# A change to a kernel

A Trainium2 kernel in raw Bass. Each change is traced through the code before it is run; then its result is given, and at the end why.

## The inputs

From the reference program:

~~~python
D_MODEL = 1024
BATCH = 1
SEQ = 512
DEPTH = 1
PLE_DIM = 256
D_MIX = D_MODEL
W_GRP = D_MIX // 4
N_HEADS_GRP = 4
HEAD_DIM = W_GRP // N_HEADS_GRP
GMLP_CHUNK = 128
RGLRU_CONV = 4
RGLRU_C = 8.0
HGRN_CHUNK = 64
POOL_WINDOWS = (2, 4, 8, 16)
D_FF = 2816
FFN_CONV = 3
EPS = 1e-6
COLS_A = 2 * W_GRP
COLS_B = 2 * W_GRP
COLS_C = 4 * W_GRP
COLS_D = W_GRP
OFF_B = COLS_A
OFF_C = OFF_B + COLS_B
OFF_D = OFF_C + COLS_C
D_PROJ = OFF_D + COLS_D
DEPTH_2 = 2
HEAD_DIM_2 = 64
ATTN_Q_HEADS = 8
ATTN_KV_HEADS = 2
ATTN_GROUP = ATTN_Q_HEADS // ATTN_KV_HEADS
ATTN_WIDTH = ATTN_Q_HEADS * HEAD_DIM_2
ATTN_KV_WIDTH = ATTN_KV_HEADS * HEAD_DIM_2
WINDOW = 128
ATTN_BLOCK = 128
RWKV_HEADS = 8
RWKV_WIDTH = RWKV_HEADS * HEAD_DIM_2
DECAY_LORA = 64
ICLR_LORA = 64
GATE_LORA = 128
RWKV_SIZES = (RWKV_WIDTH, RWKV_WIDTH, RWKV_WIDTH, DECAY_LORA, ICLR_LORA, GATE_LORA)
RWKV_COLS = sum(RWKV_SIZES)
RWKV_LN_EPS = 64e-5
RET_HEADS = 8
RET_WIDTH = RET_HEADS * HEAD_DIM_2
RET_CHUNK = 128
def setup_inputs(seed=0):
    out = dict(first_inputs(seed))
    for name, value in second_inputs(seed + 1).items():
        if name != "x":
            out[name + "_2"] = value
    return out
def setup_inputs(seed=0):
    import zlib
    import numpy as np
    out = dict(_drawn_inputs(seed))
    spreads = {}
    factors = {'a_ln_g': 8.0,
     'a_ln_b': 7.787,
     'b_ba': 8.0,
     'b_bx': 8.0,
     'c_norm_g': 5.286,
     'norm2_g': 2.71,
     'norm3_g': 26.327,
     'attn_q_norm_g_2': 8.0,
     'attn_k_norm_g_2': 8.0,
     'attn_sinks_2': 147.906,
     'rwkv_w2_2': 8.0,
     'rwkv_a0_2': 3.614,
     'rwkv_k_k_2': 7.183,
     'rwkv_k_a_2': 5.912,
     'rwkv_lnx_g_2': 6.065,
     'rwkv_lnx_b_2': 5.984,
     'norm2_g_2': 2.706}
    for name, (base, spread) in spreads.items():
        noise = np.random.default_rng([zlib.crc32(name.encode()), seed]).standard_normal(out[name].shape)
        drawn = base * np.exp(spread * noise) if base else spread * noise
        out[name] = jnp.asarray(drawn.astype(out[name].dtype))
    for name, factor in factors.items():
        out[name] = (out[name] * factor).astype(out[name].dtype)
    return out
~~~

## The kernel

This version passes the check below. Parts that the changes do not touch are left out, as marked.

~~~python
from contextlib import ExitStack
import numpy as np
import concourse.bass as bass
from concourse import mybir
F32, F32R, U32 = mybir.dt.float32, mybir.dt.float32r, mybir.dt.uint32
ACT, ALU = mybir.ActivationFunctionType, mybir.AluOpType
AX = mybir.AxisListType
P = 128
T = 512
NT = T // P
D = 1024
DC = D // P
LAYERS = 2
HD = 64
CH = 64
FFC = 2816 // P
# ... lines 17 to 19 left out
DECAY = float(np.exp(-0.5))
# ... lines 21 to 26 left out
V_MU, V_W0, V_A0, V_KK, V_KA, V_RK, V_LNG, V_LNB, V_GQ, V_GK, V_SINK = 0, 14, 18, 22, 26, 30, 34, 38, 42, 43, 44
# ... lines 28 to 30 left out
def shape_constants():
# ... lines 32 to 38 left out
    half = HD // 2
# ... lines 40 to 51 left out
    row, col = (i % CH)[:, None], np.arange(CH)[None, :]
# ... lines 53 to 56 left out
    lev = [(i[:, None] // (2 * m) == i[None, :] // (2 * m)) & (i[:, None] % (2 * m) < m) & (i[None, :] % (2 * m) >= m)
           for m in (1, 2, 4, 8, 16, 32, 64)]
# ... lines 59 to 78 left out
def build(nc, dram, out):
    ctx = ExitStack()
    with ctx:
        at = [16512]
# ... lines 83 to 97 left out
        K = {}
# ... lines 99 to 116 left out
        at[0] = base
        for name, shape in RWKV:
            K[name], _ = place(name, shape)
        end = at[0]
        at[0] = base
        for name, shape in RETAT:
            K[name], _ = place(name, shape)
        at[0] = max(end, at[0])
        z_rw, rw_at = place("z_rw", (14, T))
# ... lines 126 to 138 left out
        emb, _ = place("emb", (2, T), F32, offset=emb_at + C4)
# ... lines 140 to 148 stand in the diff
                rw[other], _ = place("rw_" + other, size, offset=over)
            rw[name], _ = place("rw_" + name, shape)
        assert at[0] <= 229376, at[0]
        at[0] = scratch
# ... lines 153 to 161 left out
        at[0] = mixer
# ... lines 163 to 168 left out
        at[0] = mixer
# ... lines 170 to 173 left out
        at[0] = max(end_rt, at[0])
        an["k"], _ = place("an_k", (2, P + T))
        assert at[0] <= 229376, at[0]
        at[0] = mixer
# ... lines 178 to 181 left out
        bank = [ctx.enter_context(nc.psum_tensor(f"bank{s}", [P, T], F32)) for s in range(6)]
# ... lines 183 to 198 left out
        pool_turn, act_turn, pe_turn, dve_turn = sem("pool_turn"), sem("act_turn"), sem("pe_turn"), sem("dve_turn")
        s1 = {n: sem("b1_" + n) for n in (
            "z", "vT", "iev", "act1", "vn", "wm", "sv", "conv", "ri", "sig", "la", "ea", "mlt", "scan", "hx", "rh", "hl", "qs", "lv",
# ... lines 202 to 208 stand in the diff
            "z", "sw", "vT", "rot", "sc", "kz", "vt", "o", "rev", "osb", "osum", "root", "silu", "done")}
# ... lines 210 to 219 left out
        def r3(ap, k):
            return ap.rearrange("p (a b) -> p a b", a=k)
# ... lines 222 to 282 left out
        def _(pool):
            for s in range(2):
                pool.sem_inc(w_split[s], 1)
            def high_part(s, I, n):
                pool.wait_ge(raw_in[s], 16 * (I + 1))
                pool.wait_ge(hi_done[s], I + 1)
                pool.sem_inc(pool_turn, 1)
                nc.gpsimd.tensor_scalar(w_hi[:, s, 0:n], raw[:, s, 0:n], 1.0, 0.0, ALU.mult, ALU.add).then_inc(w_half[s], 1)
            def low_part(s, I, n):
                pool.wait_ge(slot_done[s], I + 1)
                pool.sem_inc(pool_turn, 1)
                pool.drain()
                nc.gpsimd.tensor_tensor(w_lo[:, s, 0:n], raw[:, s, 0:n], bits(w_hi[:, s, 0:n]),
                                        ALU.subtract).then_inc(w_split[s], 1)
            def split_pair(widths, I):
                for s in range(2):
                    high_part(s, I, widths[s] * P)
                    low_part(s, I, widths[s] * P)
# ... lines 301 to 330 left out
            pool.sem_inc(s1["kh"], 1)
# ... lines 332 to 346 left out
            top, low, both = slice(0, HD), slice(HD, P), slice(0, P)
# ... lines 348 to 380 left out
            with pool.Fori(0, LAYERS) as l:
# ... lines 382 to 412 stand in the diff
                ffn_split(I)
        @block.tensor
        def _(pe):
# ... lines 416 to 418 left out
            def mm(o, a, b, first, last, shared=False):
                return nc.tensor.matmul(o, a, b, start=first, stop=last, skip_group_check=shared)
# ... lines 421 to 529 left out
            def head_sums(o, v):
                return mm(o, K["headones"][:], v, True, True)
# ... lines 532 to 577 left out
            for lev in range(8):
                pe.wait_ge(s1["qk"], lev + 1)
                for half in range(2):
# ... lines 581 to 586 left out
                    for tile in range(2):
                        for j in range(2):
                            for p in range(2):
                                sl = slice((2 * half + tile) * P, (2 * half + tile + 1) * P)
                                r = slice(p * HD, (p + 1) * HD)
                                kk, qq = (m1[("tc", "th")[lev % 2]], m1[("tb", "tg")[lev % 2]]) if lev < 7 else (m1["te"], z[:, 6:8, :])
# ... lines 593 to 608 left out
                            last = nc.tensor.transpose(o, z[:, 8 + j, n * P:(n + 1) * P], K["ident"][:])
# ... lines 610 to 640 left out
            for j in range(2):
                pe.wait_ge(s1["osq"], j + 1)
                head_sums(bank[j][:], m1["ta"][:, j, :]).then_inc(s1["on"], 1)
# ... lines 644 to 656 left out
            with pe.Fori(0, LAYERS) as l:
                I = B1_PAIRS + l * LAYER_PAIRS
                def after(name, j, k, per):
                    pe.wait_ge(s2[name], l * 4 * per + j * per + k)
                    pe.sem_inc(pe_turn, 1)
# ... lines 662 to 677 left out
                both = [(0, 0), (1, 1), (0, 1), (1, 0)]
                corners = [(0, 0), (0, 1), (1, 0), (1, 1)]
                half = [slice(0, HD), slice(HD, P)]
                def chunk(n, c):
                    return slice(n * P + c * CH, n * P + (c + 1) * CH)
                def col(n):
                    return slice(n * CH, (n + 1) * CH)
                def other(p, c):
                    return half[c if p == 0 else 1 - c]
                def lora(j):
# ... lines 688 to 748 stand in the diff
                            after("tok", j, 2, 2)
# ... lines 750 to 752 left out
                        for n in range(NT):
# ... lines 754 to 761 stand in the diff
                                    last = mm(bank[(5, 0)[p]][other(p, c), col(n)],
# ... lines 763 to 773 stand in the diff
                            for p, c in corners:
# ... lines 775 to 790 stand in the diff
                            last = mm(bank[c][half[p], n * P:(n + 1) * P], AU[half[c], p, n, 0, :],
# ... lines 792 to 804 left out
                    for n in range(NT):
                        for p, c in both:
# ... lines 807 to 815 stand in the diff
                        if i < 2 * NT - 1:
                            for p in range(2):
# ... lines 818 to 828 stand in the diff
# ... lines 829 to 833 left out
                pe.wait_ge(s2["lora_in"], l + 1)
# ... lines 835 to 838 left out
                with pe.Fori(3, RW_PAIRS - 1) as i:
# ... lines 840 to 846 stand in the diff
# ... lines 847 to 849 left out
                def query_sums(i):
                    pe.wait_ge(s4["sq"], AT_PAIRS * l + i + 1)
# ... lines 852 to 855 left out
                def key_sums():
                    pe.wait_ge(s4["sq"], AT_PAIRS * l + AT_PAIRS)
# ... lines 858 to 860 left out
                        last = nc.tensor.transpose(bank[5][:, n * P:(n + 1) * P], z_at[:, 5, n * P:(n + 1) * P], K["ident"][:])
# ... lines 862 to 873 left out
                pe.wait_ge(s4["root"], AT_PAIRS * l + 1)
# ... lines 875 to 879 left out
                O = I
                def after(sems, name, n, k=1, per=1):
                    pe.wait_ge(sems[name], (l * NT + n) * per + k)
                    pe.sem_inc(pe_turn, 1)
                def values(n):
                    if n == 0:
                        pe.wait_ge(s4["root"], AT_PAIRS * l + AT_PAIRS)
                        pe.sem_inc(pe_turn, 1)
                    for j in range(4):
                        last = nc.tensor.transpose(bank[5][:, j * P:(j + 1) * P], z_rt[:, 12 + j, n * P:(n + 1) * P], K["ident"][:])
                    last.then_inc(s3["vT"], 1)
                def attend(n):
# ... lines 892 to 898 left out
                    last.then_inc(s4["sc"], 1)
                for n in range(NT):
                    F = O + 2 * n
# ... lines 902 to 986 left out
        def _(dve):
# ... lines 988 to 990 left out
            def tt(o, a, b, op=ALU.mult):
                return v.tensor_tensor(o, a, b, op)
# ... lines 993 to 1074 left out
            def take(i, s, dst):
                scaled(s, i, dst[:, s, :], bank[3 + s] if i == 1 else None).then_inc(acc_free[s], 1)
                if s == 1:
                    dve.drain()
                    dve.sem_inc(s1["z"], 1)
# ... lines 1080 to 1084 left out
            def col(k):
                return vec[:, k:k + 1]
# ... lines 1087 to 1148 left out
            def decays(lev):
                m, e = 1 << lev, m1[("tf", "ta")[lev % 2]]
                for j in range(2):
                    lj = lf[:, j, :].rearrange("p (b m) -> p b m", m=2 * m)
                    tt(e[:, j, :].rearrange("p (b m) -> p b m", m=2 * m), lj, lj[:, :, m - 1:m].to_broadcast([P, T // (2 * m), 2 * m]), ALU.subtract)
                dve.drain()
                dve.sem_inc(s1["ex"], 1)
# ... lines 1156 to 1169 left out
                    dve.sem_inc(s1["scev"], 1)
# ... lines 1171 to 1357 left out
            def pcol(k, n=4):
                return vec2[:, k:k + n]
            with dve.Fori(0, LAYERS) as l:
# ... lines 1361 to 1365 left out
                v.tensor_scalar(rw["stay"][:], pcol(V_MU, 14), -1.0, 1.0, ALU.mult, ALU.add)
                v.scalar_tensor_tensor(rw["centre"][:], K["headones"][:], -1.0 / HD, K["ident"][:], ALU.mult, ALU.add)
# ... lines 1368 to 1371 left out
                    v.tensor_scalar(zj, h[:], rw["stay"][:, j:j + 1], None, ALU.mult)
# ... lines 1373 to 1375 left out
                def after(name, j, k, per):
                    dve.wait_ge(s2[name], l * 4 * per + j * per + k)
                def say(name, k=1):
                    dve.drain()
                    dve.sem_inc(s2[name], k)
# ... lines 1381 to 1387 stand in the diff
                        after("sig", j, 1, 1)
                        dve.sem_inc(dve_turn, 1)
                        v.tensor_tensor_scan(Lr, K["reset64"][:], eM, 0.0, ALU.mult, ALU.add)
                        dve.drain()
                    elif step == 2:
                        tt(eM, Lr, eM, ALU.subtract)
                        v.tensor_scalar(rw["end"][:], in_chunks(Lr)[:, :, CH - 1], -DECAY, None, ALU.mult)
                        say("L")
                    elif step == 4:
                        after("sig", j, 1, 1)
                        dve.sem_inc(dve_turn, 1)
                        v.tensor_scalar(kp, ra, -1.0, pcol(V_KA + j, 1), ALU.add, ALU.mult)
                        dve.drain()
                    elif step == 5:
                        v.scalar_tensor_tensor(kp, kp, 1.0, zk, ALU.add, ALU.mult)
                        dve.drain()
# ... lines 1404 to 1419 stand in the diff
                    dve.drain()
                def low(j):
# ... lines 1422 to 1444 stand in the diff
                        scaled(s, F + k, z_rt[:, 4 * j + 2 * k + s, :]).then_inc(acc_free[s], 1)
# ... lines 1446 to 1461 stand in the diff
                        say("scev")
# ... lines 1463 to 1469 left out
                    dve.drain()
# ... lines 1471 to 1477 stand in the diff
                            tt(rw["Y"][:, p], r3(bank[1 + p][:, 0:T // 2], NT), mid(K["ident64"][:], NT), ALU.add)
                        say("yi", 2)
                        if lev == 1:
# ... lines 1481 to 1493 stand in the diff
                            for p in range(2):
                                v.transpose(rw["X"][:, p].rearrange("p n t -> p (n t)"), bank[3 + p][:, 0:T // 2])
# ... lines 1496 to 1505 stand in the diff
                    if j < 3:
# ... lines 1507 to 1509 left out
                    v.tensor_copy(rw["S"][:, 1, :], bank[2][:, 0:HD])
# ... lines 1511 to 1528 stand in the diff
                rw_order = (12, 13, 0, 4, 8, 1, 5, 9, 2, 6, 10, 3, 7, 11)
                for i in range(RW_PAIRS):
# ... lines 1531 to 1536 stand in the diff
                        dve.sem_inc(s2["z"], 1)
# ... lines 1538 to 1542 left out
                    if i == 4:
# ... lines 1544 to 1549 stand in the diff
                def turned_queries(n):
# ... lines 1551 to 1569 left out
                def normalise_queries(i):
                    dve.wait_ge(s4["root"], AT_PAIRS * l + i + 1)
                    for c in (2 * i, 2 * i + 1):
                        v.scalar_tensor_tensor(z_at[:, c, :], z_at[:, c, :], pcol(V_GQ, 1), an["rs"][:, c, :], ALU.mult, ALU.mult)
                for i in range(AT_PAIRS):
                    scaled(0, I + i, z_at[:, 2 * i, :]).then_inc(acc_free[0], 1)
                    if i == AT_PAIRS - 1:
# ... lines 1577 to 1579 left out
                        dve.sem_inc(dve_turn, 1)
# ... lines 1581 to 1589 stand in the diff
                            tt(an["sq"][:, c, :], z_at[:, c, :], z_at[:, c, :])
                    dve.drain()
                    dve.sem_inc(s4["sq"], 1)
# ... lines 1593 to 1596 left out
                def gate(i, first):
# ... lines 1598 to 1605 left out
                O = I
# ... lines 1607 to 1609 left out
                def after(sems, name, n, k=1, per=1):
                    dve.wait_ge(sems[name], (l * NT + n) * per + k)
                def say(sems, name):
                    dve.drain()
                    dve.sem_inc(sems[name], 1)
                for n in range(NT):
# ... lines 1616 to 1622 left out
                    dve.wait_ge(s4["root"], AT_PAIRS * l + AT_PAIRS)
# ... lines 1624 to 1717 left out
        def _(act):
            def fn(o, i, f, **kw):
                return nc.scalar.activation(o, i, f, **kw)
            def rsqrt(o, sums, n, eps=None):
                if eps is None:
                    fn(o, sums, ACT.Ln)
                else:
                    fn(o, sums, ACT.Ln, scale=1.0 / n, bias=K["eps"][:, eps:eps + 1])
                act.drain()
                return fn(o, o, ACT.Exp, scale=-0.5)
# ... lines 1728 to 1843 left out
            for lev, at in ((5, 8), (6, 24)):
                m = 1 << lev
                k = T // (2 * m)
                low = [sml[:, at + k * j:at + k * (j + 1)] for j in range(2)]
# ... lines 1848 to 1882 left out
            for j in range(2):
# ... lines 1884 to 1886 left out
                fn(m1["ta"][:, j, :], m1["ta"][:, j, :], ACT.Exp, scale=-0.5).then_inc(s1["o"], 1)
# ... lines 1888 to 1893 left out
            def finished(j):
# ... lines 1895 to 1897 left out
                fn(x[:, j, :], x[:, j, :], ACT.Identity, scale=K["gains"][:, G_FIN, j:j + 1]).then_inc(hi_ready, 1)
            def high_half(c):
                fn(xg_hi[:, c, :], x[:, c, :], ACT.Identity, scale=K["gains"][:, G_L, c:c + 1]).then_inc(hi_ready, 1)
# ... lines 1901 to 1915 left out
            with act.Fori(0, LAYERS) as l:
# ... lines 1917 to 1921 left out
                fn(z_rw[:, 13, :], z_rw[:, 13, :], ACT.Sigmoid).then_inc(s2["lora_in"], 1)
                vec2 = K["vec2"]
                def after(name, j, k, per):
                    act.wait_ge(s2[name], l * 4 * per + j * per + k)
                    act.sem_inc(act_turn, 1)
                def vcol(k):
                    return vec2[:, k:k + 1]
                def sigmoids(j):
                    after("wa", j, 1, 1)
                    fn(rw["eM"][:], bank[0][:], ACT.Sigmoid, bias=vcol(V_W0 + j))
                    fn(rw["a"][:], bank[5][:], ACT.Sigmoid, bias=vcol(V_A0 + j)).then_inc(s2["sig"], 1)
                def keys(j):
                    fn(rw["kk"][:], z_rw[:, 4 + j, :], ACT.Identity, scale=vcol(V_KK + j))
                    fn(rw["sq"][:], z_rw[:, 4 + j, :], ACT.Square, scale=vcol(V_KK + j)).then_inc(s2["kks"], 1)
                def exponentials(j):
# ... lines 1937 to 1939 left out
                    fn(rw["eM"][:], rw["Lr"][:], ACT.Exp, scale=DECAY)
# ... lines 1941 to 1947 stand in the diff
                        last = fn(G, src, ACT.Copy)
# ... lines 1949 to 1952 left out
                def read_out(j):
# ... lines 1954 to 1980 stand in the diff
                    after("tr", j, 2, 2)
# ... lines 1982 to 1984 left out
                    for p in range(2):
                        last = fn(rw["SCB"][:, p, :, 2, :], r3(bank[1][:], NT)[:, :, p * HD:(p + 1) * HD], ACT.Copy)
# ... lines 1987 to 1992 stand in the diff
# ... lines 1993 to 2000 left out
                        if lev == 2:
                            after("w", j, 1, 1)
                            for p in range(2):
                                last = fn(rw["AW"][:, :, p, 1, :], r3(bank[(5, 0)[p]][:, 0:T // 2], NT), ACT.Copy)
# ... lines 2005 to 2010 stand in the diff
# ... lines 2011 to 2013 left out
                    if j < 3:
# ... lines 2015 to 2020 stand in the diff
# ... lines 2021 to 2024 left out
# ... lines 2025 to 2030 stand in the diff
# ... lines 2031 to 2041 left out
                for i in range(2):
                    root_of(i + 1, [(an["rs"][:, c, :], c) for c in (2 * i, 2 * i + 1)]).then_inc(s4["root"], 1)
                root_of(3, [(an["k"][:, 0, P:], 4)])
                fn(z_at[:, 5, :], bank[5][:], ACT.Copy).then_inc(s4["root"], 1)
# ... lines 2046 to 2048 left out
                def after(sems, name, n, k=1, per=1):
                    act.wait_ge(sems[name], (l * NT + n) * per + k)
                    act.sem_inc(act_turn, 1)
                for n in range(NT):
                    after(s3, "vT", n)
                    fn(rt["vt"][:], bank[5][:], ACT.Copy).then_inc(s3["vt"], 1)
# ... lines 2055 to 2064 left out
                    rsqrt(rt["sq"][:], r3(bank[4][:], 4), HD, 0).then_inc(s3["root"], 1)
# ... lines 2066 to 2138 left out
    both = [c for j in range(FFC) for c in (j, FFC + j)]
    def ffn(name, up, down):
        pairs, at = slots(up, both), 0
# ... lines 2142 to 2164 left out
        def take(order):
            return s[np.asarray(order)].reshape(-1, 2, P, DC * P)
# ... lines 2167 to 2173 left out
        gate, up = slots(w["w_ffn_gate"]).reshape(FFC, P, DC * P), slots(w["w_ffn_up"]).reshape(FFC, P, DC * P)
        pairs, at = np.stack([gate, up], 1), 0
# ... lines 2176 to 2202 left out
~~~

## The check

Each version is built for the chip and then run in the instruction-level simulator with its race detector on. The run must end, and the outputs must be finite and agree with the reference within bounds. A version can fail by a data race, a semaphore race, a deadlock, NaN or inf, wrong values, a read of memory that it has not written, or a refusal by the build. The simulator fills memory that was never written with NaN and refuses most reads of bytes that still belong to an earlier tile. The race detector takes semaphore waits and drains, with what follows from them, as order. Queue order serves between TensorE's matmuls and transposes, except in the row-tile case below; on another engine it does not order a compute instruction's write after an earlier compute instruction's read, whatever the distance. It also counts as data races, when nothing orders them, two engines on one PSUM bank and 32-partition quadrant, reads included; two matmuls from different row tiles of one tiling mode into one bank and quadrant; and two Pool instructions in which different Q7 cores both read or both write the same 16 partitions, the cores being counted from each operand's start partition. A wait on an engine's compute instruction covers its earlier compute instructions. Most reads of SBUF or PSUM bytes last written under another tensor's name are refused, padding included.

## Change 1, to the kernel above

~~~diff
--- before.py
+++ after.py
@@ -140,9 +140,9 @@
         assert emb_at + 3 * C4 // 2 <= rt_at and base + 4 * sum(int(np.prod(shape)) for _, shape in FIRST) <= emb_at
         rw = {}
         for name, shape in (("kk", (T,)), ("sq", (T,)), ("kp", (T,)), ("a", (T,)), ("Lr", (T,)), ("Dl", (T,)), ("eM", (T,)),
-                            ("bon", (T,)), ("AR", (NT, 2, P)), ("tokV", (NT, P)), ("tokK", (NT, P)), ("AW", (NT, 2, 2, HD)),
+                            ("bon", (T,)), ("AR", (NT, 3, P)), ("tokV", (NT, P)), ("tokK", (NT, P)), ("AW", (NT, 2, 2, HD)),
                             ("SCB", (2, NT, 3, CH)), ("SCK", (2, NT, 2, CH)), ("G", (2, NT, CH)), ("X", (2, NT, CH)),
-                            ("Y", (2, NT, CH)), ("TL", (2, 2, NT, CH)), ("AU", (2, NT, 2, HD)), ("pc", (NT, 2)), ("stay", (14,)), ("end", (8,)), ("centre", (P,))):
+                            ("Y", (2, NT, CH)), ("TL", (2, 2, NT, CH)), ("AU", (2, NT, 2, HD)), ("pc", (2, NT, 2)), ("stay", (14,)), ("end", (8,)), ("centre", (P,))):
             if name in ("X", "Y"):
                 over = at[0]
                 other, size = (("T", (NT, 2, HD)) if name == "X" else ("S", (2 * NT, HD)))
@@ -202,7 +202,7 @@
             "ex", "qk", "sc", "scev", "sca", "free", "ed", "edx", "kh", "qe", "khT", "khv", "o", "kv", "st", "on", "os", "osq", "pool", "dwy", "sqr",
             "gel", "sil")}
         s2 = {n: sem("rw_" + n) for n in (
-            "z", "lora_in", "wa", "sig", "kks", "L", "exp", "nrm_in", "nrm", "rn", "root", "kh", "ops", "tr", "tok",
+            "z", "lora_in", "wa", "sig", "kks", "L", "exp", "nrm_in", "nrm", "rn", "root", "pk", "ops", "tr", "tok",
             "sc", "scev", "g1", "tl", "y", "yi", "g", "xt", "gev", "w", "wev", "au", "auev", "tq", "tev", "qev", "dd", "y0", "st",
             "yo", "gd", "ysq", "yvar", "yroot", "gate", "done")}
         s3 = {n: sem("rt_" + n) for n in (
@@ -382,31 +382,56 @@
                 I = B1_PAIRS + l * LAYER_PAIRS
                 split(RW_PAIRS + 1, (DC, DC), I); I = I + RW_PAIRS
                 tl = rw["SCB"][:].rearrange("p h n s t -> p (h n) s t")[:, :, 0, :]
+                def masked(j, lev):
+                    if lev == 1:
+                        pool.wait_ge(s2["scev"], l * 16 + 4 * j + 2)
+                    elif lev > 2:
+                        pool.wait_ge(s2["y"], l * 40 + 10 * j + 2 * (lev - 2))
+                    pool.sem_inc(pool_turn, 1)
+                    nc.gpsimd.tensor_tensor(rw["TL"][:, lev % 2].rearrange("p h n t -> p (h n) t"), tl,
+                                            K["lev"][:, lev:lev + 1, :].to_broadcast([P, 8, CH]), ALU.mult)
+                    pool.drain()
+                    pool.sem_inc(s2["tl"], 1)
+                def next_operands(j):
+                    pool.wait_ge(s2["exp"], l * 8 + 2 * j + 1)
+                    pool.sem_inc(pool_turn, 1)
+                    pool.wait_ge(s2["nrm"], l * 8 + 2 * j + 2)
+                    pool.sem_inc(pool_turn, 1)
+                    nc.gpsimd.tensor_tensor(rw["bon"][:], rw["kp"][:], rw["Dl"][:], ALU.mult)
+                    pool.drain()
+                    nc.gpsimd.tensor_tensor(rw["kp"][:], rw["kp"][:], rw["eM"][:], ALU.mult)
+                    pool.wait_ge(s2["exp"], l * 8 + 2 * j + 2)
+                    pool.sem_inc(pool_turn, 1)
+                    R = rw["AR"][:, :, 1 + j % 2, :]
+                    nc.gpsimd.tensor_tensor(R, z_rw[:, j, :].rearrange("p (n t) -> p n t", n=NT), R, ALU.mult)
+                    pool.drain()
+                    pool.sem_inc(s2["pk"], 1)
                 for j in range(4):
-                    high_part(0, I + 2 * j + 1, DC * P)
-                    for lev in range(1, 6):
-                        if lev == 3:
-                            low_part(0, I + 2 * j + 1, DC * P)
-                        elif lev == 4:
-                            high_part(1, I + 2 * j + 1, DC * P)
-                        elif lev == 5:
-                            low_part(1, I + 2 * j + 1, DC * P)
-                        if lev == 1:
-                            pool.wait_ge(s2["scev"], l * 16 + 4 * j + 2)
-                        elif lev > 2:
-                            pool.wait_ge(s2["y"], l * 40 + 10 * j + 2 * (lev - 2))
-                        pool.sem_inc(pool_turn, 1)
-                        nc.gpsimd.tensor_tensor(rw["TL"][:, lev % 2].rearrange("p h n t -> p (h n) t"), tl,
-                                                K["lev"][:, lev:lev + 1, :].to_broadcast([P, 8, CH]), ALU.mult)
-                        pool.drain()
-                        pool.sem_inc(s2["tl"], 1)
+                    F = I + 2 * j
+                    masked(j, 1)
+                    masked(j, 2)
+                    if j > 0:
+                        high_part(1, F, DC * P)
+                        low_part(1, F, DC * P)
+                    high_part(0, F + 1, DC * P)
+                    masked(j, 3)
+                    low_part(0, F + 1, DC * P)
+                    masked(j, 4)
+                    high_part(1, F + 1, DC * P)
+                    masked(j, 5)
+                    low_part(1, F + 1, DC * P)
                     pool.wait_ge(s2["st"], l * 28 + 7 * j + 1)
                     pool.sem_inc(pool_turn, 1)
                     nc.gpsimd.tensor_tensor(x[:, 2 * j:2 * j + 2, :], x[:, 2 * j:2 * j + 2, :],
                                             z_rt[:, 15:16, :].to_broadcast([P, 2, T]), ALU.mult)
                     pool.drain()
                     pool.sem_inc(s2["tl"], 1)
-                    split_pair((DC, DC), I + 2 * j + 2)
+                    high_part(0, F + 2, DC * P)
+                    if j < 3:
+                        next_operands(j + 1)
+                    low_part(0, F + 2, DC * P)
+                high_part(1, I + 8, DC * P)
+                low_part(1, I + 8, DC * P)
                 split(RET_PAIRS - 2 * NT + AT_PAIRS - 1, (DC, DC), I + 2 * NT + 1); I = I + RET_PAIRS + AT_PAIRS
                 split(O_PAIRS, (DC, 4), I); I = I + O_PAIRS
                 split(X_OUT, (DC, DC), I); I = I + X_OUT
@@ -688,61 +713,60 @@
                     mm(bank[0][:], K["w2"][0:HD, j, :], z_rw[0:HD, 12, :], True, True)
                     mm(bank[5][:], K["a2"][HD:P, j, :], z_rw[HD:P, 12, :], True, True).then_inc(s2["wa"], 1)
                 def sums(j, k):
-                    if k == 3:
-                        after("kks", j, 1, 1)
-                        after("nrm_in", j, 1, 1)
+                    if k % 2 == 0:
+                        after(("kks", "nrm_in")[k // 2], j, 1, 1)
                     to, frm, at = bank[k // 2], rw[("sq", "bon")[k // 2]], slice(k % 2 * 2 * P, (k % 2 + 1) * 2 * P)
                     last = head_sums(to[:, at], frm[:, at])
-                    if k == 0:
+                    if k % 2:
                         last.then_inc(s2["nrm"], 1)
                 def variance(j):
-                    after("ysq", j, 1, 1)
-                    head_sums(bank[3][:], rw["Lr"][:]).then_inc(s2["yvar"], 1)
-                    mm(bank[2][:], K["g2"][:, j, :], z_rw[:, 13, :], True, True).then_inc(s2["gate"], 1)
+                    after("ysq", j, 2, 2)
+                    head_sums(bank[0][:], rw["sq"][:]).then_inc(s2["yvar"], 1)
+                    mm(bank[5][:], K["g2"][:, j, :], z_rw[:, 13, :], True, True).then_inc(s2["gate"], 1)
+                FILLS = ((22, 4, 4, 5, 5, 4, 5, 3, 5, 4, 5, 5, 3, 4, 2, 2, 2, 3, 3, 3, 3),
+                         (7, 3, 4, 6, 6, 5, 6, 4, 6, 1, 6, 7, 7, 5, 3, 2, 2, 4, 4, 4, 4))
                 def rwkv_pair(j):
                     F = I + 2 * j
                     G, X, Y, AU, AW, SCB, SCK = (rw[k] for k in ("G", "X", "Y", "AU", "AW", "SCB", "SCK"))
+                    R = 1 + j % 2
+                    fills = iter(FILLS[min(j, 1)])
                     passes = 0
-                    def fill(k):
+                    def fill():
                         nonlocal passes
+                        k = next(fills)
                         while k:
                             s, lo = passes // 24, passes % 24
                             n = min(k, 24 - lo)
                             part(s % 2, F + s // 2, lo, lo + n)
                             passes, k = passes + n, k - n
-                    fill(14)
+                    fill()
+                    after("ops", j, 1, 2)
                     if j > 0:
-                        variance(j - 1)
-                    fill(7)
-                    after("kh", j, 1, 1)
+                        after("ysq", j - 1, 1, 2)
+                    for n in range(NT):
+                        for p, c in both:
+                            last = mm(bank[3 + p][half[c], n * P:(n + 1) * P], rw["eM"][half[p], chunk(n, c)],
+                                      rw["AR"][half[p], n, 0:R + 1:R, half[c]], True, True)
+                    last.then_inc(s2["sc"], 1)
                     for n in range(NT):
                         mm(bank[0][:, n * P:(n + 1) * P], z_rw[:, 8 + j, n * P:(n + 1) * P], rw["centre"][:], True, True)
                     for n in range(NT):
                         last = nc.tensor.transpose(bank[5][:, n * P:(n + 1) * P], rw["bon"][:, n * P:(n + 1) * P], K["ident"][:])
                     last.then_inc(s2["tr"], 1)
-                    fill(3)
-                    if j > 0:
-                        after("yroot", j - 1, 1, 1)
-                    after("ops", j, 1, 1)
-                    for n in range(NT):
-                        for p, c in both:
-                            last = mm(bank[3 + p][half[c], n * P:(n + 1) * P], rw["eM"][half[p], chunk(n, c)],
-                                      rw["AR"][half[p], n, :, half[c]], True, True)
-                    last.then_inc(s2["sc"], 1)
+                    fill()
+                    after("ops", j, 2, 2)
                     for n in range(NT):
                         nc.tensor.transpose(bank[1][:, n * P:(n + 1) * P], rw["Dl"][:, n * P:(n + 1) * P], K["ident"][:])
+                    for n in range(NT):
+                        last = nc.tensor.transpose(bank[2][:, n * P:(n + 1) * P], rw["AR"][:, n, 0, :], K["ident"][:])
+                    last.then_inc(s2["tr"], 1)
                     after("tok", j, 1, 2)
                     for n in range(NT):
                         for p, c in both:
                             last = mm(bank[(5, 0)[p]][half[c], n * P:(n + 1) * P], rw["kp"][half[p], chunk(n, c)],
-                                      rw["AR"][half[p], n, :, half[c]], True, True)
+                                      rw["AR"][half[p], n, 0:R + 1:R, half[c]], True, True)
                     last.then_inc(s2["sc"], 1)
-                    if j > 0:
-                        after("gd", j - 1, 1, 1)
-                    for n in range(NT):
-                        last = nc.tensor.transpose(bank[2][:, n * P:(n + 1) * P], rw["AR"][:, n, 0, :], K["ident"][:])
-                    last.then_inc(s2["tr"], 1)
-                    fill(14)
+                    fill()
                     for lev in range(1, 6):
                         after("tl", j, lev, 6)
                         if lev == 1:
@@ -754,8 +778,8 @@
                             for p, c in corners:
                                 last = mm(bank[1 + p][other(p, c), col(n)], rw["TL"][half[c], lev % 2, p, n, :], X[half[c], p, n, :], True, True)
                         last.then_inc(s2["y"], 2)
+                        fill()
                         if lev == 2:
-                            fill(3)
                             after("scev", j, 4, 4)
                             for n in range(NT):
                                 for p, c in corners:
@@ -763,11 +787,14 @@
                                               SCK[half[c], p, n, 0, :], rw["tokV"][half[c], n, half[p]], True, True)
                             last.then_inc(s2["w"], 1)
                         elif lev == 3 and j < 3:
-                            fill(4)
                             after("wev", j, 1, 1)
                             lora(j + 1)
-                        else:
-                            fill(5)
+                        elif lev == 4 and j > 0:
+                            if j < 3:
+                                after("sig", j + 1, 1, 1)
+                            else:
+                                after("wev", j, 1, 1)
+                            variance(j - 1)
                         after("gev", j, 2 * lev - 1, 11)
                         after("yi", j, 2 * lev, 10)
                         for n in range(NT):
@@ -775,16 +802,18 @@
                                 h = other(p, c)
                                 last = mm(bank[3 + p][half[c], col(n)], Y[h, p, n, :], G[h, p, n, :], True, True)
                         last.then_inc(s2["g"], 2)
-                        fill(4 if lev == 3 and j < 3 else 5)
+                        fill()
                     after("wev", j, 1, 1)
                     after("gev", j, 11, 11)
+                    if j > 0:
+                        after("gd", j - 1, 1, 1)
                     for n in range(NT):
                         for p, c in corners:
                             h = other(p, c)
                             last = mm(bank[p][half[c], n * P:(n + 1) * P], G[h, p, n, :],
                                       AW[h, n, p].rearrange("p a b -> p (a b)"), True, True)
                     last.then_inc(s2["au"], 1)
-                    fill(4 if j < 3 else 3)
+                    fill()
                     after("auev", j, 2, 2)
                     for n in range(NT):
                         for p, c in both:
@@ -807,9 +836,12 @@
                             last = mm(bank[4 + c][half[p], col(n)], rw["tokV"][half[c], n, half[p]], SCK[half[c], p, n, 1, :],
                                       False, False, True)
                     last.then_inc(s2["y0"], 1)
-                    fill(3 if j < 3 else 2)
+                    fill()
                     after("qev", j, 1, 1)
                     after("y0", j, 1, 1)
+                    if j < 3:
+                        sums(j + 1, 0)
+                        sums(j + 1, 1)
                     for i in range(1, 2 * NT):
                         n, c = i // 2, i % 2
                         after("st", j, i, 7)
@@ -818,11 +850,11 @@
                                 last = mm(bank[2 + c][half[p], col(n)], rw["T"][half[p], n, c, :], rw["S"][half[p], i, :], False, True, True)
                             last.then_inc(s2["dd"], 1)
                         for p in range(2):
-                            last = mm(bank[4 + c][half[p], col(n)], rw["S"][half[p], i, :], rw["AR"][half[p], n, 1, half[c]], False, True, True)
-                        if j < 3 and 1 < i < 6:
-                            sums(j + 1, 5 - i)
-                        elif i < 2 * NT - 1 and passes < 96:
-                            fill(1 if j == 3 else 2 if i == 1 else 96 - passes)
+                            last = mm(bank[4 + c][half[p], col(n)], rw["S"][half[p], i, :], rw["AR"][half[p], n, R, half[c]], False, True, True)
+                        if j < 3 and i < 3:
+                            sums(j + 1, i + 1)
+                        if i < 2 * NT - 1:
+                            fill()
                     assert passes == 96
                     last.then_inc(s2["yo"], 1)
                 late(0, I, xg, full, xg_ready, DC * (2 * l + 3))
@@ -840,7 +872,7 @@
                     for s in range(2):
                         slot(s, I + i, xg, full)
                 slot(0, I + RW_PAIRS - 1, xg, full)
-                for k in range(3, -1, -1):
+                for k in range(4):
                     sums(0, k)
                 slot(1, I + RW_PAIRS - 1, xg, full)
                 I = I + RW_PAIRS
@@ -1381,7 +1413,7 @@
                 def in_chunks(ap):
                     return ap.rearrange("p (i t) -> p i t", t=CH)
                 kk, sq, kp, ra, Lr, Dl, eM, bon = (rw[k][:] for k in ("kk", "sq", "kp", "a", "Lr", "Dl", "eM", "bon"))
-                A_, R_ = rw["AR"][:, :, 0, :], rw["AR"][:, :, 1, :]
+                A_ = rw["AR"][:, :, 0, :]
                 def decays(j, step):
                     zr, zk = z_rw[:, j, :], z_rw[:, 4 + j, :]
                     if step == 1:
@@ -1404,16 +1436,18 @@
                     elif step == 6:
                         v.scalar_tensor_tensor(bon, zr, pcol(V_RK + j, 1), kp, ALU.mult, ALU.mult)
                         say("nrm_in")
-                def gated(j):
+                def normal(j):
                     zk = z_rw[:, 4 + j, :]
                     after("yroot", j, 1, 1)
                     dve.sem_inc(dve_turn, 1)
-                    v.scalar_tensor_tensor(zk, zk, pcol(V_LNG + j, 1), Lr, ALU.mult, ALU.mult)
+                    v.scalar_tensor_tensor(zk, zk, pcol(V_LNG + j, 1), bank[0][:], ALU.mult, ALU.mult)
                     dve.drain()
                     v.scalar_tensor_tensor(zk, zk, pcol(V_LNB + j, 1), z_rw[:, j, :], ALU.add, ALU.add)
                     dve.drain()
+                def gated(j):
+                    zk = z_rw[:, 4 + j, :]
                     after("gate", j, 1, 1)
-                    tt(zk, zk, bank[2][:])
+                    tt(zk, zk, bank[5][:])
                     say("gd")
                 def high(j):
                     v.tensor_copy(y1_hi[:, j, :], z_rw[:, 4 + j, :])
@@ -1422,23 +1456,37 @@
                     tt(y1_lo[:, j, :], z_rw[:, 4 + j, :], bits(y1_hi[:, j, :]), ALU.subtract)
                     say("done")
                 def norms(j):
-                    after("nrm", j, 1, 1)
+                    after("nrm", j, 1, 2)
                     dve.sem_inc(dve_turn, 1)
                     v.tensor_scalar(bank[0][:], bank[0][:], 1e-24, None, ALU.max)
                     say("rn")
+                def first_operands():
+                    R = rw["AR"][:, :, 1, :]
+                    after("exp", 0, 2, 2)
+                    after("nrm", 0, 2, 2)
+                    tt(bon, kp, Dl)
+                    tt(R, r3(z_rw[:, 0, :], NT), R)
+                    dve.drain()
+                    tt(kp, kp, eM)
                 def keys_hat(j):
-                    zr, zv = z_rw[:, j, :], z_rw[:, 8 + j, :]
-                    after("exp", j, 1, 1)
-                    tt(bon, kp, Dl)
-                    v.tensor_copy(rw["pc"][:], R_.rearrange("p n (c t) -> p n c t", c=2)[:, :, :, CH - 1])
-                    dve.drain()
-                    tt(R_, r3(zr, NT), R_)
-                    tt(kp, kp, eM)
-                    dve.drain()
-                    tt(zr, bank[1][:], zv)
                     after("root", j, 1, 1)
-                    tt(kk, kk, bank[0][:])
-                    say("kh")
+                    tt(bank[0][:], kk, bank[0][:])
+                    dve.drain()
+                def negated(j):
+                    v.scalar_tensor_tensor(A_, r3(bank[0][:], NT), -1.0, A_, ALU.mult, ALU.mult)
+                def rated(j):
+                    tt(bank[0][:], ra, bank[0][:])
+                    dve.drain()
+                def operands(j):
+                    if j > 0:
+                        dve.wait_ge(s2["pk"], l * 3 + j)
+                    tt(Dl, bank[0][:], Dl)
+                    tt(eM, bank[0][:], eM)
+                    say("ops")
+                def bonus(j):
+                    after("nrm", j, 2, 2)
+                    tt(z_rw[:, j, :], bank[1][:], z_rw[:, 8 + j, :])
+                    say("ops")
                 def rwkv_pair(j):
                     F = I + 2 * j
                     def take(s, k):
@@ -1446,16 +1494,6 @@
                     def key_scores(p):
                         tt(rw["SCK"][:, p].rearrange("p n s t -> p n (s t)"), r3(bank[(5, 0)[p]][:], NT), mid(K["rwmask"][:], NT))
                         say("scev")
-                    if j > 0:
-                        keys_hat(j)
-                    v.scalar_tensor_tensor(A_, r3(kk, NT), -1.0, A_, ALU.mult, ALU.mult)
-                    tt(ra, ra, kk)
-                    dve.drain()
-                    tt(Dl, ra, Dl)
-                    tt(eM, ra, eM)
-                    say("ops")
-                    if j > 0:
-                        gated(j - 1)
                     after("sc", j, 1, 2)
                     for p in range(2):
                         tt(rw["SCB"][:, p, :, 0:2, :].rearrange("p n s t -> p n (s t)"), r3(bank[3 + p][:], NT), mid(K["rwmask"][:], NT))
@@ -1471,7 +1509,6 @@
                     for p in range(2):
                         v.transpose(rw["X"][:, p].rearrange("p n t -> p (n t)"), first[p])
                     say("g1")
-                    take(0, 0)
                     for lev in range(1, 6):
                         after("y", j, 2 * lev, 10)
                         for p in range(2):
@@ -1481,13 +1518,14 @@
                             after("sc", j, 2, 2)
                             key_scores(0)
                         elif lev == 2:
-                            take(1, 0)
-                        elif lev == 4 and j > 0:
-                            low(j - 1)
-                        elif lev == 5:
-                            take(0, 1)
-                            if j < 3:
-                                decays(j + 1, 1)
+                            take(0, 0)
+                        elif lev == 3 and j > 1:
+                            low(j - 2)
+                        elif lev == 4 and j < 3:
+                            decays(j + 1, 1)
+                        elif lev == 5 and j > 0:
+                            normal(j - 1)
+                            gated(j - 1)
                         if lev < 5:
                             after("g", j, 2 * lev, 10)
                             dve.sem_inc(dve_turn, 1)
@@ -1496,10 +1534,12 @@
                             say("xt", 2)
                         if lev == 1:
                             key_scores(1)
-                        elif lev == 3 and j > 0:
-                            high(j - 1)
-                        elif lev == 4 and j < 3:
-                            decays(j + 1, 4)
+                        elif lev == 2 and j > 1:
+                            high(j - 2)
+                        elif lev == 4:
+                            if j < 3:
+                                decays(j + 1, 4)
+                            take(1, 0)
                     after("au", j, 1, 1)
                     v.tensor_copy(rw["AU"][:, 1].rearrange("p n s t -> p (n s t)"), bank[1][:])
                     say("auev")
@@ -1511,18 +1551,23 @@
                     say("st")
                     after("tev", j, 1, 1)
                     for c in range(2):
-                        rc = rw["AR"][:, :, 1, c * CH:(c + 1) * CH]
+                        rc = rw["AR"][:, :, 1 + j % 2, c * CH:(c + 1) * CH]
                         tt(rc, rc, r3(bank[c][:], NT)[:, :, 0:HD], ALU.add)
                     say("qev")
                     for i in range(1, 2 * NT - 1):
                         n, c = i // 2, i % 2
                         after("dd", j, i + 1, 7)
                         dve.sem_inc(dve_turn, 1)
-                        v.scalar_tensor_tensor(rw["S"][:, i + 1, :], rw["S"][:, i, :], rw["pc"][:, n, c:c + 1],
+                        v.scalar_tensor_tensor(rw["S"][:, i + 1, :], rw["S"][:, i, :], rw["pc"][:, j % 2, n, c:c + 1],
                                                bank[2 + c][:, n * HD:(n + 1) * HD], ALU.mult, ALU.add)
                         say("st")
+                        if i == 2:
+                            take(0, 1)
+                        elif j < 3 and i != 3:
+                            {1: norms, 4: keys_hat, 5: negated, 6: rated}[i](j + 1)
                     if j < 3:
-                        norms(j + 1)
+                        operands(j + 1)
+                        bonus(j + 1)
                     if j == 3:
                         after("tl", j, 6, 6)
                     take(1, 1)
@@ -1531,6 +1576,7 @@
                     for s in range(2):
                         if i == RW_PAIRS - 1 and s == 1:
                             norms(0)
+                            first_operands()
                             keys_hat(0)
                         shifted(i, s, rw_order[2 * i + s])
                     if i == 0:
@@ -1544,6 +1590,10 @@
                         for step in range(4, 7):
                             decays(0, step)
                 I = I + RW_PAIRS
+                negated(0)
+                rated(0)
+                operands(0)
+                bonus(0)
                 for j in range(4):
                     rwkv_pair(j)
                 I = I + RET_PAIRS
@@ -1581,9 +1631,11 @@
                         turned_queries(0)
                     scaled(1, I + i, z_at[:, 2 * i + 1, :]).then_inc(acc_free[1], 1)
                     if i == 0:
+                        normal(3)
                         gated(3)
-                        high(3)
-                        low(3)
+                        for j in (2, 3):
+                            high(j)
+                            low(j)
                     dve.drain()
                     for c in (2 * i, 2 * i + 1):
                         if c < 5:
@@ -1941,7 +1993,8 @@
                 def to_end(j):
                     for i in range(8):
                         at = slice(i * CH, (i + 1) * CH)
-                        fn(rw["Dl"][:, at], rw["Lr"][:, at], ACT.Exp, scale=DECAY, bias=rw["end"][:, i:i + 1])
+                        last = fn(rw["Dl"][:, at], rw["Lr"][:, at], ACT.Exp, scale=DECAY, bias=rw["end"][:, i:i + 1])
+                    last.then_inc(s2["exp"], 1)
                 def swapped(p, src):
                     G = rw["G"][:, p].rearrange("p n t -> p (n t)")
                     if p == 0:
@@ -1954,27 +2007,30 @@
                     after("yo", j, 1, 1)
                     y = z_rw[:, 4 + j, :].rearrange("p (n c t) -> p n c t", n=NT, c=2)
                     for c in range(2):
-                        fn(y[:, :, c, :], r3(bank[4 + c][:, 0:T // 2], NT), ACT.Copy)
+                        last = fn(y[:, :, c, :], r3(bank[4 + c][:, 0:T // 2], NT), ACT.Copy)
+                    last.then_inc(s2["ysq"], 1)
+                def receptance(j):
+                    fn(rw["pc"][:, j % 2], rw["Lr"][:].rearrange("p (n c t) -> p n c t", n=NT, c=2)[:, :, :, CH - 1], ACT.Exp, scale=-DECAY)
+                    fn(rw["AR"][:, :, 1 + j % 2, :], r3(rw["Lr"][:], NT), ACT.Exp, scale=-DECAY).then_inc(s2["exp"], 1)
+                def key_root(j):
+                    after("rn", j, 1, 1)
+                    rsqrt(bank[0][:], bank[0][:], 1).then_inc(s2["root"], 1)
                 def turn(n):
                     for g in range(4):
                         to, frm = slice(g * HD // 2, (g + 1) * HD // 2), slice((g ^ 1) * HD // 2, ((g ^ 1) + 1) * HD // 2)
                         last = fn(turned[to, :, :], tile_of(z_rt, 0, 8, n)[frm, :, :], ACT.Copy)
                     last.then_inc(s3["sw"], 1)
+                def squared_out(j):
+                    fn(rw["sq"][:], z_rw[:, 4 + j, :], ACT.Square).then_inc(s2["ysq"], 1)
                 def spread(j):
-                    act.drain()
-                    fn(rw["Lr"][:], z_rw[:, 4 + j, :], ACT.Square).then_inc(s2["ysq"], 1)
-                    if j == 3:
-                        turn(0)
                     after("yvar", j, 1, 1)
-                    rsqrt(rw["Lr"][:], bank[3][:], HD, 1).then_inc(s2["yroot"], 1)
+                    rsqrt(bank[0][:], bank[0][:], HD, 1).then_inc(s2["yroot"], 1)
                 def rwkv_pair(j):
                     if j > 0:
                         read_out(j - 1)
-                    fn(rw["AR"][:, :, 1, :], r3(rw["Lr"][:], NT), ACT.Exp, scale=-DECAY).then_inc(s2["exp"], 1)
-                    after("rn", j, 1, 1)
-                    rsqrt(bank[0][:], bank[0][:], 1).then_inc(s2["root"], 1)
-                    if j > 0:
-                        spread(j - 1)
+                    else:
+                        receptance(0)
+                        key_root(0)
                     after("tr", j, 1, 2)
                     fn(rw["tokV"][:].rearrange("p n e -> p (n e)"), bank[0][:], ACT.Copy)
                     fn(rw["tokK"][:].rearrange("p n e -> p (n e)"), bank[5][:], ACT.Copy).then_inc(s2["tok"], 1)
@@ -1987,6 +2043,8 @@
                     last.then_inc(s2["tok"], 1)
                     after("g1", j, 1, 1)
                     swapped(1, rw["AU"][:].rearrange("p h n s t -> p (h n s t)")[:, 0:NT * CH])
+                    if j > 0:
+                        squared_out(j - 1)
                     if j < 3:
                         table(SIGMOID)
                     for lev in range(1, 6):
@@ -2005,6 +2063,8 @@
                             last.then_inc(s2["wev"], 1)
                         elif lev == 3 and j < 3:
                             table(LOG_EXP)
+                        elif lev == 4 and j > 0:
+                            spread(j - 1)
                     after("au", j, 1, 1)
                     fn(rw["AU"][:, 0].rearrange("p n s t -> p (n s t)"), bank[0][:], ACT.Copy).then_inc(s2["auev"], 1)
                     after("tq", j, 1, 1)
@@ -2015,6 +2075,8 @@
                         keys(j + 1)
                         exponentials(j + 1)
                         to_end(j + 1)
+                        key_root(j + 1)
+                        receptance(j + 1)
                 act.wait_ge(s2["z"], 2 * l + 2)
                 act.sem_inc(act_turn, 1)
                 keys(0)
@@ -2025,6 +2087,9 @@
                 for j in range(4):
                     rwkv_pair(j)
                 read_out(3)
+                act.drain()
+                squared_out(3)
+                turn(0)
                 spread(3)
                 def gate_sigmoid(i):
                     act.wait_ge(o_gate, l * O_PAIRS + i + 1)
~~~

### Trace

1. Hunks in order.
 - Sizes: `AR` grows from (NT,2,P) to (NT,3,P), `pc` from (NT,2) to (2,NT,2).
 - Semaphores: `kh` goes, `pk` comes.
 - Pool: the loop becomes `masked` plus split halves, with a new `next_operands`.
 - PE: `sums`, `variance`, fills, score order and `R` change.
 - DVE: `keys_hat` and the head of `rwkv_pair` are cut into `first_operands`, `keys_hat`, `negated`, `rated`, `operands`, `bonus`; `gated` into `normal` and `gated`.
 - ACT: `receptance`, `key_root`, `squared_out`, `spread` move; `exp` and `ysq` now count 2 per pair.

2. Space. `AR` adds 4*128*4 = 2048 bytes and `pc` adds 32. The limit is `assert at[0] <= 229376`; the placements before it are left out, so no total can be formed.

3. Fill counts must meet `assert passes == 96`. Calls per pair: 2 before the levels, 5 levels times 2 = 10, one after `au`, one after `y0`, then i = 1..6 gives 6, so 20. Line `if i < 2 * NT - 1` with NT = 4 admits i = 1..6. One more call is the `fill()` at the start, then one after `tr`, one after the second `sc`: 3+10+1+1+6 = 21. Each row has 21 entries. Row 0: 22+4+4=30; levels 5,5,4,5,3,5,4,5,5,3 = 44, 74; then 4,2 = 80; then 2,2,3,3,3,3 = 16, 96. Row 1: 7+3+4=14; 6,6,5,6,4,6,1,6,7,7 = 54, 68; 5,3 = 76; 2,2,4,4,4,4 = 20, 96. The assert holds.

4. Weight slots against Pool order. In a pair, passes 0–23 are slot 0 of F, 24–47 slot 1 of F, 48–71 slot 0 of F+1, 72–95 slot 1 of F+1. Pool for j > 0 does `masked` 1 and 2 and only then splits slot 1 of F. PE row 1 cumulative: 7,10,14 before level 1; 20 and 26 in level 1. The fill after the level-1 `y` ends at 20, and the fill after `g` ends at 26, needing slot 1 of F. Pool's `masked(j,2)` has no wait for level 2 (`elif lev > 2`), so it runs before PE reaches pass 24. Then `high_part(1, F)` waits only for DMA and the previous slot's `hi_done`, and `low_part(1, F)` for `slot_done`. These belong to the previous pair's slot 1, finished when its passes reach 96. No cycle there.
 Next, `high_part(0,F+1)` waits `hi_done[0]` for F: slot 0 ends at pass 24, in level 1. `masked(j,3)` then waits `y` at 2, level 1's `y`, already past. `low_part(0,F+1)` waits `slot_done[0]`. `masked(j,4)` waits level 2's `y`. `high_part(1,F+1)` needs slot 1 of F through its high passes, perhaps by pass 48. Row 1 after level 2: 31,37; level 3: 41,47; level 4: 48,54. PE's level 5 `after("tl", j, 5, 6)` needs `masked(j,5)`, which follows `high_part(1,F+1)`; pass 48 is reached at the fill after level 4's `y`. Row 1's entry of exactly 1 fits. Level 4's second fill reads slot 0 of F+1, split by `high_part(0,F+1)` before `masked(j,3)`. No cycle.
 Row 0: 22,26,30; level 1: 35,40; 44,49; 52,57; 61,66; 69. Here `high_part(1,F+1)` again precedes `masked(0,5)`; pass 48 comes in level 2. Passes above 48 in level 2 need `high_part(0,F+1)`, before `masked(0,3)` which waits level 1. Fine.

5. End of the pair on Pool: the product on `x` waits `st` at 7j+1, then `high_part(0,F+2)` waits slot 0 of F+1 at pass 64. Row 1 reaches 68 after level 5, 73 after `au`. `next_operands(j+1)` then waits `exp` at 8l+2(j+1)+1 and +2. Both `exp` increments of pair j+1 come from ACT after its loop: `to_end` then `receptance`. ACT reaches them after `tq` work and then `key_root(j+1)` between, waiting `rn` from DVE's `norms(j+1)` at i = 1. `norms` waits `nrm` at 2(j+1)+1, from `sums(j+1,1)`, issued before i = 1 and after `kks`, which `keys` posts. No Pool dependence.
 `low_part(0,F+2)` follows `next_operands`; the second `nrm` needs `nrm_in`, posted by DVE step 6 of the decays. Steps 4 runs at level 4; steps 5 and 6 run in left-out lines or the ones kept (`if j < 3:` near line 1505). After pair j's last fill, pair j+1's first 7 passes need slot 0 of F+2, hence `high_part`, and later passes `low_part`. `nrm` second increment comes at i = 2, long before. No cycle.

6. Does the Pool write of `kp`, `bon`, `R` race with readers? `kp` in `decays` is written by DVE at levels 4; PE reads old `kp` in the second `sc` scores. That ordering predates the change and the score wait is followed by `key_scores`. The Pool product on `kp` waits `nrm` 2, and `nrm` follows `nrm_in`, covering DVE's writes. Pool's `bon` product overwrites `bon` after PE has read it for `sums` k = 2,3: `nrm` 2 is the last of them. `Dl` is covered by `exp` 1; `eM` by `exponentials`, earlier on ACT. `Dl` is then overwritten by DVE in `operands` after `pk`. Closed by `dve.wait_ge(s2["pk"], l * 3 + j)`, three per layer, j = 1..3.

7. `R` alternates. Slot 1+(j+1)%2 is written by `receptance(j+1)` while PE still reads slot 1+j%2 for pair j. The older reader of that slot is pair j−1's output, ended at `yo`, which `read_out(j-1)` awaits on ACT. A_ at slot 0: `exponentials` rewrites it for j+1, as lines left out show; PE's last reads are the `sc` scores and the transpose, before `au`. The strided view `n, 0:R + 1:R` for R = 1 gives 0,1 and for R = 2 gives 0 and 2 (stop 3, step 2). Correct.

8. Does `z_rw[:, j, :]` race? Pool reads `z_rw[:, j+1]` for R; DVE's `bonus(j+1)` then overwrites it, after `pk`. DVE step 6 also reads it earlier, and `say("nrm_in")` drains after that read. For pair 0, `first_operands` reads and `bonus(0)` overwrites after `say`. Closed.

9. PSUM banks in the tail. The `sums` write bank 0 and 1. Bank 0 and 1 were read by DVE in the `qev` sums (`bank[c]`, c = 0,1) and by ACT after `tq`. PE waits `qev` before `sums(j+1,0)`. Bank 1 is written at i = 1 by k = 2. DVE `norms` touches bank 0 at i = 1, after `nrm` 1, while k = 2,3 go to bank 1. `keys_hat` at i = 4, `negated`, `rated` and `operands` read bank 0; PE next writes bank 0 with the `centre` products, after `after("ops", j, 1, 2)`. `bonus` reads bank 1, PE writes bank 1 with the `Dl` transposes after `after("ops", j, 2, 2)`. Closed. Bank 3 and 4: the first scores write banks 3 and 4; bank 4 holds the old output, read by ACT `read_out`, closed by `after("ysq", j - 1, 1, 2)`; bank 5 likewise, before the `tokK` transposes. Bank 3 was read by DVE at `dd` i = 5 (c = 1, n = 2), before `st`. Banks 2: last `dd` at i = 6, read by DVE, `st` waited by i = 7.

10. `variance(j-1)` in level 4 writes banks 0 and 5. Bank 0 and 5 hold `w` (read by ACT into `AW`, `wev`) and then `lora(j+1)` results in 0 and 5, read by `sigmoids`. For j < 3 the wait is `sig` of j+1; for j = 3 it is `wev`. `normal` at level 5 reads bank 0, `gated` bank 5, and PE's `au` into bank 0 waits `gd`. Row tiles: `head_sums` uses K = 128; queue order serves.
 Level dependence: DVE `normal(j-1)` at level 5 waits `yroot` from ACT's `spread` at level 4, which waits `yvar`, after `ysq` 2 from `squared_out`. PE at level 4 issues `variance` after the `y`. ACT's level-4 work for `gev` precedes `spread`, and `yvar` needs `ysq` 2, done before the levels, and `sig`, done at level 3 (for j = 3 `wev`, done at level 2). No cycle. For `sig(j+1)`: ACT's `sigmoids` runs around level 3 and waits `wa`, after `wev`.

11. `sq` is written by `squared_out(j-1)` on ACT and again by `keys(j+1)`. PE reads it at `variance(j-1)`, before `yvar`; ACT's `spread` waits `yvar` before `keys(j+1)`. Its previous read, `sums(j, 0..1)`, posts `nrm`; DVE `norms` waits it and posts `rn`, awaited in `key_root`. Closed. `squared_out` reads `z_rw[:,4+j-1]` written by ACT's `read_out`, with the `tr` and `tok` work and `after("g1")` between. An own-engine read after write needs a completion: PE waits `ysq` 1 before the first scores, DVE waits `sc` then posts `g1`, and ACT awaits `g1` before it. The chain closes it.
 `read_out` writes `z_rw[:,4+j-1]`, last read by decays and by `keys`; both ordered earlier.

12. `pc` is (2,NT,2), written by `receptance` from `Lr` as exp(-DECAY*Lr) at position CH-1, which matches the old copy of R. DVE uses it with `j % 2`; the first use in pair j follows `exp` 2 through `pk` or `first_operands`. `Lr` rewritten by DVE decays(j+1,1) at level 4 after `exp`/`pk` of pair j. Closed.

13. `rated` writes bank 0 as `ra*kk`; is `negated`'s read of bank 0 ordered before `rated`'s write? `negated(j)` reads bank 0 with no drain of its own; `rated` writes bank 0 in place. In the loop, `negated` runs at i = 5, and at i = 6 a `dd` wait and `say("st")` stand between: `say` drains at i = 6 before `rated`. For pair 0 the lines are `negated(0)` then `rated(0)` adjacent on DVE. `negated(0)` reads bank 0 and `rated(0)` runs `tt(bank[0][:], ra, bank[0][:])` with no drain or wait. The check states that queue order on an engine other than TensorE does not order a write after an earlier read, whatever the distance. So these two are unordered.

14. Test for a closing line: `negated` holds one instruction; `rated` begins with the write and drains only after it. The lines between `I = I + RW_PAIRS` and `for j in range(4)` are printed whole. Nothing orders the pair, on every schedule. `first_operands` has a milder neighbour: `tt(bon, kp, Dl)` then drain, then `tt(kp, kp, eM)`, closed by its drain.

15. Weighing: steps 3 to 12 close. The write of bank 0 in `rated(0)` after the read in `negated(0)` is certain at the first layer, before any pair's scores. The forecast is a data race reported on bank 0 between those two DVE instructions; no deadlock or wrong size was found that would come earlier.

Verdict before the run: it fails with a data race (chance of passing: 22 in 100).

### Result

The version passed the check. It also gave the right result on a Trainium2 chip.

## Why change 1 passed

A near version failed with a data race:

~~~text
RaceCondition: Single-core race (core 0)
WRITE(rw_bon_122) without proper synchronization with prior op READ(rw_bon_122) which is PE instruction #2975, but this WRITE is only synchronized with PE instructions through #2974.
Prior Instruction I-3927 :  PE Matmult out=[dt.float32@bank1_set:[[512, 128], [1, 256]]] in=[dt.float32@rw_bon_122_set:[[512, 128], [1, 256]], dt.float32@headones_59_set:[[128, 128], [1, 128]]] start_tensor_calc=True stop_tensor_calc=True tile_size=(128, 128) tile_position=(0, 0) 
[cut]
~~~

From that version to this one:

~~~diff
--- before.py
+++ after.py
@@ -1464,4 +1464,5 @@
                     R = rw["AR"][:, :, 1, :]
                     after("exp", 0, 2, 2)
+                    after("nrm", 0, 2, 2)
                     tt(bon, kp, Dl)
                     tt(R, r3(z_rw[:, 0, :], NT), R)
~~~

The tight place is `bon`. `sums(0, k)` now runs `for k in range(4)`: k = 0, 1 read `sq` into bank 0, and k = 2, 3 read `bon` into bank 1. `nrm` rises at each odd k. `norms` waits only for the first rise, so it says nothing of the `bon` reads. `first_operands` then overwrites `bon` with `tt(bon, kp, Dl)`, and `after("nrm", 0, 2, 2)` holds that until k = 3 is done.

The near version lacks this line. Its message names a PE matmul on `rw_bon` and `headones` into `bank1`, #2975, with the write ordered only through #2974. That fits k = 2 just behind the k = 1 matmul that `norms` awaited (likely; the half of `bon` is not printed). The old kernel ran k downward with the one increment at k = 0, so its `nrm` covered every read. For later pairs Pool's `next_operands` waits for `l * 8 + 2 * j + 2`.

`negated(0)` then `rated(0)` was not reported. No printed line between them adds order, so why the detector accepts it is not settled by this run.

The trace in hindsight. Step 15 went wrong on the first pair, by resting the forecast on it: `negated(0)`, `rated(0)`, "Nothing orders the pair, on every schedule". It turned the check's sentence on a write after an earlier read into a certain report. The passing version contains this pair and no race was reported, so the certainty was false; the printed lines do not show why.

Step 6 treated `bon` for Pool only. Step 14 looked at `first_operands` just for its drain. Neither tested DVE's write for pair 0 against PE's reads, the place where the near version fails; `last.then_inc` at odd k together with `after("nrm", 0, 2, 2)` shows the ordering.

Step 3 first counts 20 fills, then correctly 21. In step 4 row 0's level 5 ends at 71 and 74, not 69; the conclusion there stands.

To carry over. When a change reorders reads and splits one completion count into several, match each overwrite to the increment that follows the last read of that buffer, on the first-pair path as well as the steady one.
